# A change to a kernel

A Trainium2 kernel in Tile. Each change is traced through the code before it is run; then its result is given, and at the end why.

## The inputs

From the reference program:

~~~python
D_MODEL = 1024
BATCH = 1
SEQ = 512
DEPTH = 1
HEAD_DIM = 64
N_SB = 4
N_MOBA = 4
N_FOX = 4
N_DSA = 4
BRANCH_W = 4 * HEAD_DIM
N_BRANCH = 4
Q_BLOCK = 128
MOBA_BLOCK = 256
MOBA_TOPK = 3
MOBA_Q_CHUNK = 32
DSA_TOPK = 256
IDX_HEADS = 8
IDX_DIM = 32
T5_BUCKETS = 32
T5_MAX_DIST = 128
D_FF = 2816
CONV_W = 3
RMS_EPS = 1e-6
NEG_BIG = -1e30
IN_SIZES = (
    [BRANCH_W] * 3
    + [BRANCH_W] * 3
    + [BRANCH_W] * 3 + [N_FOX]
    + [BRANCH_W, HEAD_DIM, HEAD_DIM]
    + [IDX_HEADS * IDX_DIM, IDX_DIM, IDX_HEADS]
)
P_IN = int(sum(IN_SIZES))
IN_SPLITS = tuple(int(v) for v in np.cumsum(IN_SIZES)[:-1])
DEPTH_2 = 2
MIX_WIDTH = D_MODEL
N_GROUPS = 4
GROUP_WIDTH = MIX_WIDTH // N_GROUPS
EPS = 1e-6
ROPE_THETA = 10000.0
MLA_HEADS = 4
MLA_NOPE = 64
MLA_ROPE = 32
MLA_V = GROUP_WIDTH // MLA_HEADS
MLA_Q_LORA = 256
MLA_KV_LORA = 128
ATTN_BLOCK = 128
SG_HEADS = 4
SG_CHUNK = 128
SG_HALF = GROUP_WIDTH
HG_HEADS = 4
HG_KEY = 128
HG_VAL = GROUP_WIDTH // HG_HEADS
RET_QK = 64
def setup_inputs(seed=0):
    out = dict(first_inputs(seed))
    for name, value in second_inputs(seed + 1).items():
        if name != "x":
            out[name + "_2"] = value
    return out
def setup_inputs(seed=0):
    import zlib
    import numpy as np
    out = dict(_drawn_inputs(seed))
    spreads = {}
    factors = {}
    for name, (base, spread) in spreads.items():
        noise = np.random.default_rng([zlib.crc32(name.encode()), seed]).standard_normal(out[name].shape)
        drawn = base * np.exp(spread * noise) if base else spread * noise
        out[name] = __import__('jax').numpy.asarray(drawn.astype(out[name].dtype))
    for name, factor in factors.items():
        out[name] = (out[name] * factor).astype(out[name].dtype)
    return out
~~~

## The kernel

This version passes the check below. Parts that the changes do not touch are left out, as marked.

~~~python
import math
from contextlib import ExitStack, contextmanager
import numpy as np
import concourse.bass as bass
import concourse.tile as tile
from concourse import mybir
from concourse.bass import AP
F32 = mybir.dt.float32
F32R = mybir.dt.float32r
BF16 = mybir.dt.bfloat16
I32 = mybir.dt.int32
U32 = mybir.dt.uint32
AF = mybir.ActivationFunctionType
OP = mybir.AluOpType
AX = mybir.AxisListType
P = 128
T = 512
NT = 4
D = 1024
KD = 8
FF = 2816
KF = 22
NEG = -1e30
TAKEN = -3e38
def shape_constants():
# ... lines 26 to 74 left out
    for h in range(4):
        sel[h, h * 128:(h + 1) * 128] = -1
# ... lines 77 to 84 stand in the diff
class Stream:
    def __init__(self, gen, n, start, end, lane=""):
        self.gen, self.n, self.start, self.end, self.lane = gen, n, start, end, lane
# ... lines 88 to 93 stand in the diff
        nc = tc.nc
        pool = lambda **k: ctx.enter_context(tc.tile_pool(**k))
        self.cp = pool(name="cp", bufs=1)
        self.slots = {"H": 8, "X": 16, "T": 6}
        self.pools = dict.fromkeys(self.slots, pool(name="sp", bufs=1))
        self.rp = pool(name="rp", bufs=RAW)
        self.wp = pool(name="wp", bufs=SPL)
        self.tp = pool(name="tp", bufs=8)
        self.dp = pool(name="dp", bufs=1, space=bass.MemoryType.DRAM)
        self.n = 0
# ... lines 104 to 110 stand in the diff
        self.ones = cp.tile([P, 1], F32, name="ones")
        nc.vector.memset(self.ones, 1.0)
        self.mhalf = cp.tile([P, 16], F32, name="mhalf")
        nc.vector.memset(self.mhalf, -0.5)
        self.halfpi = cp.tile([P, 1], F32, name="halfpi")
        nc.vector.memset(self.halfpi, math.pi / 2)
        self.identb = cp.tile([P, P], BF16, name="identb")
        nc.vector.tensor_copy(self.identb, self.ident)
        self.identr = cp.tile([P, P], F32R, name="identr")
        nc.vector.tensor_copy(self.identr, self.ident)
    def push(self, gen, soon=False):
        w = Work(gen)
        self.queue.insert(1 if soon else len(self.queue), w)
# ... lines 124 to 155 stand in the diff
    PLACE = {"h": "H", "mix": "H", "xh": "X", "xl": "X", "mh": "X", "ml": "X", "uh": "U", "ul": "U",
             "qk": "W", "V": "W", "hq": "Q", "yh": "Y", "yl": "Y", "oh": "Y", "ol": "Y", "gate": "G"}
    SHORT = ("R", "sq", "g", "u", "hd", "cv", "rows", "out", "lv", "rst")
    def S(self, name="s", dt=F32):
        tag = self.PLACE.get(name, "T" if name in self.SHORT else "A" + self.lane)
        if tag not in self.slots:
            tag = "T"
        return self.pools[tag].tile([P, T], dt, name=self.nm(name), tag=tag, bufs=self.slots[tag])
    @contextmanager
    def phase(self, banks, **slots):
        pool = lambda **k: self.tc.tile_pool(name=self.nm("ph"), bufs=1, reuse_waits="tile", **k)
        with pool() as p, pool(space=bass.MemoryType.PSUM) as q:
            self.slots.update(slots)
            self.pools.update(dict.fromkeys(slots, p))
            self.banks, self.bank_pool = banks, q
            yield
        for t in slots:
            del self.slots[t], self.pools[t]
    def bank(self, tag, name):
        if tag not in self.banks:
            tag = "P" if tag[0] == "P" and "P" in self.banks else "W"
        return self.bank_pool.tile([P, T], F32, name=self.nm(name), tag="b" + tag, bufs=self.banks[tag])
# ... lines 178 to 184 stand in the diff
    def small(self, n, name="m"):
        return self.tp.tile([P, n], F32, name=self.nm(name), tag=f"t{n}")
    def copy(self, out, in_):
        self.flip ^= 1
        if self.flip:
            self.nc.scalar.activation(out, in_, AF.Copy)
        else:
            self.nc.vector.tensor_copy(out, in_)
    def split(self, src, hi, lo, scale=None):
        nc = self.nc
        if scale is None:
            nc.scalar.activation(hi, src, AF.Copy)
            nc.vector.tensor_tensor(lo, src, hi.bitcast(F32), op=OP.subtract)
        else:
            nc.scalar.activation(hi, src, AF.Copy, scale=scale)
            nc.vector.scalar_tensor_tensor(lo, src, scale, hi.bitcast(F32), op0=OP.mult, op1=OP.subtract)
# ... lines 201 to 206 stand in the diff
        for c0, n in segs:
            nc.sync.dma_start(rv[:, :, at:at + n],
                              W[k0 * P:(k0 + nk) * P, c0:c0 + n].rearrange("(k p) c -> p k c", p=P))
            at += n
        wh = self.wp.tile([P, 1024], F32R, name=self.nm("wh"), tag="wh")
        wl = self.wp.tile([P, 1024], F32R, name=self.nm("wl"), tag="wl")
        w = rep * ncol
        out = []
        for t in (wh, wl):
            out.append(t[:, :nk * w].rearrange("p (k c) -> p k c", k=nk))
        if rep == 1:
            self.split(raw[:, :nk * ncol], wh[:, :nk * w], wl[:, :nk * w])
        else:
# ... lines 220 to 225 stand in the diff
        step = max(1, min(K, 1024 // ncol))
        for k0 in range(0, K, step):
# ... lines 228 to 238 stand in the diff
        ps = [self.wps() for _ in range(nm)]
        for k0, nk, (h, l) in self.units(W, K, segs, rep):
            for j in range(nm):
                for k in range(nk):
# ... lines 243 to 249 stand in the diff
        shared = ncol <= 256
        if shared:
            ps = [self.wps() for _ in range(2)]
            ps = [ps[t // 2][:, (t % 2) * 256:(t % 2) * 256 + ncol] for t in range(NT)]
        else:
            ps = [self.wps()[:, :ncol] for _ in range(NT)]
        for k0, nk, (h, l) in self.units(W, K, segs):
            for t in range(NT):
                for k in range(nk):
                    s = slice(t * P, (t + 1) * P)
# ... lines 260 to 266 stand in the diff
        total = sum(ap.shape[0] for _, ap in parts)
        self.colt = self.cp.tile([P, total], F32, name="colt")
        self.col0 = {}
        at = 0
        groups = []
        for key, ap in parts:
            self.col0[key] = at
            r = 0
            while r < ap.shape[0]:
                g, o = divmod(at + r, P)
                n = min(P - o, ap.shape[0] - r)
                if g == len(groups):
                    groups.append([])
                groups[g].append((o, ap[r:r + n]))
                r += n
            at += ap.shape[0]
        for g, items in enumerate(groups):
            t = self.S("rows")
            rows = min(P, total - g * P)
# ... lines 286 to 290 left out
    def col(self, key, i=0):
        c = self.col0[key] + i
        return self.colt[:, c:c + 1]
    class Next:
        def __init__(self, net, gain, scales=(None,)):
            self.net, self.gain, self.scales = net, gain, scales
            self.hi, self.lo = [None] * KD, [None] * KD
            self.acc = [None] * len(scales)
        def add(self, k, t):
            net, nc = self.net, self.net.nc
            if self.gain is not None:
                self.hi[k], self.lo[k] = net.S("xh", F32R), net.S("xl", F32R)
                net.split(t, self.hi[k], self.lo[k], self.gain(k))
            for i, scale in enumerate(self.scales):
                sq = net.S("sq")
                if scale is None:
                    nc.scalar.activation(sq, t, AF.Square)
                else:
                    nc.scalar.activation(sq, t, AF.Square, scale=scale(k))
                if self.acc[i] is None:
# ... lines 311 to 323 stand in the diff
        nc = self.nc
        acc = None
        for t in tiles:
            sq = self.S(name)
            nc.scalar.activation(sq, t, AF.Square)
            if acc is None:
                acc = sq
            else:
                nc.vector.tensor_tensor(acc, acc, sq, op=OP.add)
        return acc
    def token_sums(self, accs):
        nc = self.nc
        p = self.ps()
        for i, acc in enumerate(accs):
            for t in range(NT):
                nc.tensor.matmul(p[:, i * NT + t:i * NT + t + 1], acc[:, t * P:(t + 1) * P], self.ones,
                                 start=True, stop=True)
        return p
    def rstd(self, p, n, width, eps=1e-6):
        nc = self.nc
        ms = self.small(n, "ms")
        nc.vector.tensor_scalar(ms, p, 1.0 / width, eps, op0=OP.mult, op1=OP.add)
        r = self.small(n, "r")
        nc.gpsimd.tensor_tensor(r, ms, self.mhalf[:, :n], op=OP.pow)
        return r
    def spread(self, r, name="R"):
        nc = self.nc
        hl = self.tp.tile([P, 4], F32R, name=self.nm("rh"), tag="rh"), self.tp.tile([P, 4], F32R, name=self.nm("rl"), tag="rl")
        self.split(r, *hl)
        p = self.ps()
        for t in range(NT):
            for i in range(2):
                nc.tensor.matmul(p[:, t * P:(t + 1) * P], hl[i][:, t:t + 1].to_broadcast([P, P]), self.identr,
                                 start=i == 0, stop=i == 1)
        R = self.S(name)
        nc.scalar.activation(R, p, AF.Copy)
        return R
    def to_ktiles(self, Y):
        nc = self.nc
        hi, lo = [], []
# ... lines 364 to 372 left out
    def load_x(self):
        nc, x = self.nc, self.a["x"]
        xin = [[self.S("xin") for _ in range(2)] for _ in range(NT)]
# ... lines 376 to 379 left out
    def enter(self, xin, key):
        nc = self.nc
        ss = self.small(8, "ss")
        for t in range(NT):
            for j in range(2):
                junk = self.S("junk")
                nc.scalar.activation(junk, xin[t][j], AF.Square, accum_out=ss[:, t * 2 + j:t * 2 + j + 1])
        s2 = self.small(4, "s2")
        v = ss.rearrange("p (t j) -> p t j", j=2)
        nc.vector.tensor_tensor(s2, v[:, :, 0], v[:, :, 1], op=OP.add)
        r = self.rstd(s2, NT, D)
        hi, lo = [], []
        self.xt = self.dp.tile([KD, P, T], F32, name="xt")
        for k in range(KD):
            p = self.ps()
            for t in range(NT):
                nc.tensor.transpose(p[:, t * P:(t + 1) * P], xin[t][k // 4][:, (k % 4) * P:(k % 4 + 1) * P], self.ident)
            a, b, c = self.S("xt"), self.S("xh", F32R), self.S("xl", F32R)
            nc.vector.tensor_copy(a, p)
            self.split(a, b, c, self.col(key, k))
# ... lines 400 to 406 stand in the diff
        nc.scalar.dma_start(tab[:32, :8], a["t5_bias"])
        th, tl = self.tp.tile([32, 8], F32R, name="tabh"), self.tp.tile([32, 8], F32R, name="tabl")
        self.split(tab[:32, :8], th, tl)
        cols = ((0, 512), (512, 128))
        oh = [self.S("oh") for _ in cols]
        ng = [self.S("ng") for _ in cols]
        ohr = []
        for i, (c0, n) in enumerate(cols):
            nc.scalar.dma_start(oh[i][:32, :n], a["buckets"][:, c0:c0 + n])
            ohr.append(self.S("ohr", F32R))
            nc.scalar.activation(ohr[i][:32, :n], oh[i][:32, :n], AF.Copy)
            nc.scalar.dma_start(ng[i][:, :n], a["future"][0:1, c0:c0 + n].to_broadcast([P, n]))
# ... lines 419 to 434 left out
    def first_consts(self):
# ... lines 436 to 444 left out
        self.causalb = self.cp.tile([P, P], BF16, name="causalb")
        self.nc.vector.tensor_copy(self.causalb, t[:, 3 * P:])
# ... lines 447 to 460 stand in the diff
        nc = self.nc
        def weights(t, h):
            n = (t + 1) * P
            p = self.ps()
            mm(h, t, p, n)
# ... lines 466 to 469 left out
            nm, sm = self.small(1, "nm"), self.small(1, "sm")
            if add is None:
# ... lines 472 to 493 left out
        for t in range(NT):
            for h in range(4):
                cur = weights(t, h)
                if last is not None:
                    values(*last)
                last = cur
                yield
        values(*last)
    def qk(self, q, k):
        def mm(h, t, p, n):
            rows = slice(64 * (h % 2), 64 * (h % 2) + 64)
# ... lines 505 to 524 stand in the diff
        def packed(s, t):
            return (t[0], t[1][:, :384], t[2][:, :256], t[1][:, 384:])[s]
        for pr in range(2):
            for hh in range(2):
                rows = slice(64 * hh, 64 * hh + 64)
                sp, wt = [None] * NT, [None] * NT
                sph, spl = [self.S("sph", F32R) for _ in range(3)], [self.S("spl", F32R) for _ in range(2)]
                spl.append(sph[2][:, 256:])
                wts = [self.S("wt") for _ in range(3)]
                for s in range(NT - 1, -1, -1):
                    n = T - s * P
                    p = self.ps()
                    nc.tensor.matmul(p[:, :n], k[pr][rows, s * P:(s + 1) * P], q[pr][rows, s * P:], start=True, stop=True)
# ... lines 538 to 572 left out
        nc.scalar.activation(e, e, AF.Exp, scale=-1.0)
# ... lines 574 to 598 left out
    def select_keys(self, iq, ik, iw, out):
        nc = self.nc
        for t in range(1, NT):
            n = (t + 1) * P
            acc = self.S("isc")
            for h in range(8):
                rows = slice(32 * (h % 4), 32 * (h % 4) + 32)
# ... lines 606 to 609 left out
                w = iw[:, t * 8 + h:t * 8 + h + 1]
                if h == 0:
                    nc.vector.tensor_scalar(acc[:, :n], e[:, :n], w, 0.0, op0=OP.mult, op1=OP.add)
                else:
                    nc.vector.scalar_tensor_tensor(acc[:, :n], e[:, :n], w, acc[:, :n], op0=OP.mult, op1=OP.add)
                yield
            nc.vector.tensor_tensor(acc[:, t * P:n], acc[:, t * P:n], self.causal, op=OP.add)
            oth = self.S("iso")
            for i in range(16):
                m8 = self.small(8, "m8")
                nc.vector.max(m8, acc[:, :n])
                nc.vector.match_replace(oth[:, :n], m8, acc[:, :n], TAKEN)
                acc, oth = oth, acc
# ... lines 623 to 637 stand in the diff
            def evac(j, p):
                m = mp * 4 + j
                if mixed[m] is None:
                    mixed[m] = self.S("mix")
                    nc.vector.scalar_tensor_tensor(mixed[m], G[m], 1.0, p, op0=OP.add, op1=OP.mult)
                else:
# ... lines 644 to 668 stand in the diff
        def ready(i, o, name):
            if keep is not None:
                keep(name, o)
# ... lines 672 to 678 stand in the diff
            o = [], []
            yield from self.stick_breaking(*qkv_sb, o)
            ready(0, o, "o_sb")
            self.t5_vectors()
            self.need(mb)
            q, k, V = qkv_mb
            z = [self.t5_tile(i) for i in range(4)]
            O = self.pair("O")
            yield from self.softmax_heads(self.qk(q, k), lambda hh, t: z[hh][:, 384 - P * t:512], value(V), O)
            ready(1, self.to_ktiles(O), "o_mb")
            self.need(fx)
            q, k, V = qkv_fx
# ... lines 691 to 724 left out
    def residual(self, W, K, xh, xl, h, factor=1.0, width=256, nxt=None):
        nc = self.nc
        for c0 in range(0, D, width):
            def evac(j, p):
                t = h[c0 // P + j]
                if factor == 1.0:
                    nc.vector.tensor_tensor(t, t, p, op=OP.add)
                else:
                    nc.vector.scalar_tensor_tensor(t, p, factor, t, op0=OP.mult, op1=OP.add)
                if nxt is not None:
                    nxt.add(c0 // P + j, t)
            yield from self.proj_a(W, K, [(c0, width)], xh, xl, evac)
# ... lines 737 to 748 stand in the diff
                def evac(j, p):
# ... lines 750 to 771 stand in the diff
        c0, c1 = self.col0["norm_final_g"], self.col0["ffn1_norm"]
        self.nc.vector.tensor_tensor(c, self.colt[:, c0:c0 + 8], self.colt[:, c1:c1 + 8], op=OP.mult)
# ... lines 774 to 796 stand in the diff
        for mp in range(11):
# ... lines 798 to 816 stand in the diff
    def layer_consts(self):
        t = self.S("layer")
# ... lines 819 to 855 left out
    def lower_bounds(self):
# ... lines 857 to 860 left out
        for l in range(2):
            self.lb.append(self.cp.tile([P, 4], F32, name=f"lb{l}"))
            self.omlb.append(self.cp.tile([P, 4], F32, name=f"omlb{l}"))
# ... lines 864 to 883 left out
    def gated_norm(self, O, gate, gain, centred):
# ... lines 885 to 888 left out
        if centred:
            mean = self.small(16, "gmean")
# ... lines 891 to 895 left out
        for t in range(NT):
            sq = self.S("osq")
            nc.gpsimd.tensor_tensor(sq[:, :256], O[t], O[t], op=OP.mult)
            nc.vector.tensor_reduce(ms[:, t * 4:t * 4 + 4], v(sq[:, :256]), axis=AX.X, op=OP.add)
        rs = self.rstd(ms, 16, 64)
        for t in range(NT):
            nc.gpsimd.tensor_tensor(gate[t], gate[t], gain, op=OP.mult)
# ... lines 903 to 918 stand in the diff
        nc.sync.dma_start(masks[:, :448], self.a["levels"])
        restart = [self.S("rst") for _ in range(2)]
        for i in range(2):
            nc.sync.dma_start(restart[i], self.a["restart"][:, i * T:(i + 1) * T])
        Of = [self.S("O") for _ in range(2)]
        O = [Of[t // 2][:, (t % 2) * 256:(t % 2 + 1) * 256] for t in range(NT)]
        for pr in range(2):
            (wf, F), (wq, Q) = env["f"][pr], env["q"][pr]
            self.need(wf, wq)
            K = []
            for j in range(2):
                h, f = pr * 2 + j, F[j]
                K.append(self.S("kk"))
# ... lines 932 to 947 left out
    def hgrn_head(self, h, kk, q, b64, b128, hv_work, Of, masks):
# ... lines 949 to 979 left out
        work, V = hv_work
# ... lines 981 to 1020 left out
    def retention(self, env, l, c):
        nc = self.nc
        (wq, q), (wk, k), (wv, V), (wg, G) = env["rq"], env["rk"], env["rv"], env["rg"]
# ... lines 1024 to 1031 left out
        for h in range(4):
            g = self.S("dec")
            nc.sync.dma_start(g, self.a["decay"][:, h * T:(h + 1) * T])
            rows = slice(64 * (h % 2), 64 * (h % 2) + 64)
# ... lines 1036 to 1055 left out
    def mla(self, env, l, c):
# ... lines 1057 to 1060 left out
        ms = self.small(8, "mms")
        nc.vector.tensor_scalar(ms[:, :4], p[:, :4], 1.0 / 256, 1e-6, op0=OP.mult, op1=OP.add)
        nc.vector.tensor_scalar(ms[:, 4:], p[:, 4:8], 1.0 / 128, 1e-6, op0=OP.mult, op1=OP.add)
        rr = self.small(8, "mr")
        nc.gpsimd.tensor_tensor(rr, ms, self.mhalf[:, :8], op=OP.pow)
        Rq, Rk = self.spread(rr[:, :4]), self.spread(rr[:, 4:])
        lh, ll = [], []
        for i in range(3):
            x, y = self.S("lh", F32R), self.S("ll", F32R)
            self.split(lat[i], x, y, self.col("mla_q_norm", 2 * l + i) if i < 2 else self.col("mla_kv_norm", l))
            lh.append(x)
            ll.append(y)
        cos, sin = self.load_rope(2), self.load_rope(3)
# ... lines 1074 to 1080 stand in the diff
            self.rotate(t, cos, sin, c["rot32"], rope)
            yield
        self.rotate(pe[0], cos, sin, c["rot32"], rope)
        wh, wl = self.wunit(a["mla_w_ukv_2"][l], 0, 1, [(0, 512)])
        V = self.pair("V")
        for h in range(4):
            p = self.ps()
            s = slice(h * P, (h + 1) * P)
            self.acc(p, wh[:, 0, s], wl[:, 0, s], lh[2], ll[2], True, True)
# ... lines 1090 to 1092 left out
            k.append(t)
# ... lines 1094 to 1100 left out
        def mm(h, t, p, n):
# ... lines 1102 to 1105 left out
    def spatial(self, env, l, c):
# ... lines 1107 to 1141 left out
        for h in range(4):
            p = self.ps()
            nc.tensor.matmul(p[:, :256], wt[h // 2][:, (h % 2) * P:(h % 2 + 1) * P], Vs[h // 2][:, (h % 2) * 256:(h % 2 + 1) * 256],
                             start=True, stop=True)
            b = self.col("sg_b_s", l * 4 + h)
# ... lines 1147 to 1149 left out
            yield
        env["yb"] = Y
    def mixer(self, h, l, norm, nxt, keep=None):
        with self.phase({"W": 2, "P1": 3, "P2": 3}, W=10, Q=8, Y=4, A1=MA, A2=MB):
            self.mixer_parts(h, l, norm, nxt, keep)
# ... lines 1155 to 1163 stand in the diff
        env["f"].append(tin(1696, name="hq"))
        env["q"].append(tin(1184, name="hq"))
        env["hg"] = rin(2208, AF.Silu)
        def more(at):
            if at == "half":
                env["rq"], env["rk"] = tin(2464, name="hq"), tin(2720, name="hq")
            elif at == "latent":
                env["rv"], env["rg"] = rin(2976, AF.Copy), rin(3232, AF.Silu)
            elif at == "all":
                env["u"], env["v"] = rin(416, AF.Gelu, name="hq"), rin(672, AF.Gelu, name="hq")
# ... lines 1174 to 1176 left out
        def part(name, y):
            y = self.to_ktiles(y)
            if keep is not None:
                keep(f"y{l}{name}", y)
            at = 256 * "abcd".index(name)
            left[0] -= 1
            self.push(self.residual(a["w_out_2"][l][at:at + 256], 2, *y, h, width=256, nxt=None if left[0] else nxt))
        def parts(*names):
            if not c:
                c.update(self.layer_consts())
            for name in names:
                yield from getattr(self, {"a": "mla", "b": "spatial", "c": "hgrn", "d": "retention"}[name])(env, l, c)
                part(name, env.pop("y" + name))
# ... lines 1190 to 1198 stand in the diff
            nc.sync.dma_start(pin[t], a["p_2"][l, 0, t * P:(t + 1) * P, :])
        ph, pl = self.to_ktiles(pin)
        for mp in range(4):
# ... lines 1202 to 1208 stand in the diff
                t = h[mp * 2 + j]
# ... lines 1210 to 1216 stand in the diff
        nc = self.nc
        if key is not None:
            r = self.rstd(self.token_sums(norm.acc)[:, :NT], NT, D)
            for k in range(KD):
                nc.scalar.activation(h[k], h[k], AF.Copy, scale=self.col(key, k))
        for t in range(NT):
            for j in range(2):
                p = self.ps()
# ... lines 1225 to 1227 left out
                if key is not None:
# ... lines 1229 to 1232 left out
    def load_columns(self):
# ... lines 1234 to 1236 left out
        self.columns([
            ("norm_mix_g", m(a["norm_mix_g"])), ("norm_ffn_g", m(a["norm_ffn_g"])), ("norm_final_g", v(a["norm_final_g"])),
# ... lines 1239 to 1244 left out
    def run(self, out):
        norm = self.next_norm("norm_ffn_g")
# ... lines 1247 to 1254 stand in the diff
        self.conv_ffn(h, norm, nxt)
        start = lambda n=nxt: self.between(h, n)
        for l in range(2):
            norm = self.next_norm("mix_norm", l)
            self.swiglu(h, start, "ffn1", l, norm)
# ... lines 1260 to 1269 stand in the diff
    "x", "norm_mix_g", "norm_ffn_g", "norm_final_g", "w_in", "fox_b_f", "t5_bias", "w_gate", "w_branch", "w_out",
    "w_up", "conv_w", "conv_b", "w_down", "p_2", "positions_2", "ffn1_norm_2", "ffn1_w_gate_2", "ffn1_w_up_2",
    "ffn1_w_down_2", "mix_norm_2", "w_in_2", "mla_q_norm_2", "mla_w_uq_2", "mla_kv_norm_2", "mla_w_ukv_2",
    "sg_ln_2", "sg_w_s_2", "sg_b_s_2", "hg_lb_logits_2", "hg_norm_2", "ret_norm_2", "w_out_2", "ffn2_norm_2",
    "ffn2_w_gate_2", "ffn2_w_up_2", "ffn2_w_down_2", "ple_norm_2", "ple_w_proj_2", "ple_w_gate_2", "final_norm_2",
]
def kernel(**inputs):
    import concourse.bacc as _bacc
    import concourse.tile as _tile
    from concourse.bass_utils import run_bass_kernel_spmd as _run
# ... lines 1280 to 1290 left out
~~~

## The check

Each version is built for the chip and then run in the instruction-level simulator with its race detector on. The run must end, and the outputs must be finite and agree with the reference within bounds. A version can fail by a data race, a semaphore race, a deadlock, NaN or inf, wrong values, a read of memory that it has not written, or a refusal by the build. The simulator fills memory that was never written with NaN and refuses most reads of bytes that still belong to an earlier tile. Tile gives a tile its slot at its first write; tiles of one tag take their slots in the order in which the code first writes them, while other ready work may be reordered; a deadlock over slots is found when the kernel is built. The race detector takes semaphore waits and drains, with what follows from them, as order. Queue order serves between TensorE's matmuls and transposes, except in the row-tile case below; on another engine it does not order a compute instruction's write after an earlier compute instruction's read, whatever the distance. It also counts as data races, when nothing orders them, two engines on one PSUM bank and 32-partition quadrant, reads included; two matmuls from different row tiles of one tiling mode into one bank and quadrant; and two Pool instructions in which different Q7 cores both read or both write the same 16 partitions, the cores being counted from each operand's start partition. A wait on an engine's compute instruction covers its earlier compute instructions. Most reads of SBUF or PSUM bytes last written under another tensor's name are refused, padding included.

## Change 1, to the kernel above

~~~diff
--- before.py
+++ after.py
@@ -77,8 +77,10 @@
     c["heads"] = sel
     return {k: np.ascontiguousarray(v.astype(f)) for k, v in c.items()}
 PASS = 0.2134 / 512
+LATE = 5.0, 10.0
 MA, MB = 15, 15
 RAW, SPL = 3, 3
+AHEAD, EVAC, BEHIND = 1000, -1000, 1000
 class Work:
     def __init__(self, gen):
         self.gen, self.done = gen, False
@@ -88,6 +90,9 @@
         self.at = 0.0
     def time(self):
         return self.start + (self.end - self.start) * self.at / self.n
+class Scale:
+    def __init__(self, R=None, r=None):
+        self.R, self.r = R, r
 class Net:
     def __init__(self, ctx, tc, a):
         self.tc, self.nc, self.a = tc, tc.nc, a
@@ -104,7 +109,12 @@
         self.flip = 0
         self.queue = []
         self.spent = 0.0
+        self.clock = 0.0
+        self.late = []
+        self.held = []
+        self.spare = []
         self.lane = ""
+        self.rank = None
         cp = self.cp
         self.ident = cp.tile([P, P], F32, name="ident")
         nc.sync.dma_start(self.ident, a["ident"])
@@ -124,32 +134,63 @@
         return w
     def step(self):
         w = self.queue[0]
+        own = self.tc.cur_priority
+        if self.rank is not None:
+            self.tc.cur_priority = self.rank
         try:
-            self.spent += next(w.gen)
+            t = next(w.gen)
+            self.spent += t
+            self.clock += t
+            self.run_late()
         except StopIteration:
             w.done = True
             self.queue.pop(0)
+        if self.rank is not None:
+            self.rank, self.tc.cur_priority = self.tc.cur_priority, own
+    def later(self, *items):
+        self.late += [(self.clock + t, f) for t, f in items]
+    def run_late(self, all=False):
+        while self.late and (all or self.clock >= self.late[0][0]):
+            self.late[0][1]()
+            self.late.pop(0)
+        if not self.late:
+            for evac, j, p in self.held:
+                evac(j, p)
+            self.held = []
+    def result(self, evac, j, p):
+        if self.late:
+            self.held.append((evac, j, p))
+        else:
+            evac(j, p)
     def need(self, *works):
         while not all(w.done for w in works):
             self.step()
+        if self.held:
+            self.run_late(True)
     def drain(self):
         while self.queue:
             self.step()
     def merge(self, streams, total, end):
         self.spent = 0.0
         live = list(streams)
+        tc = self.tc
+        for s in live:
+            s.rank = tc.cur_priority
+        self.rank = tc.cur_priority + EVAC
         while live:
             s = min(live, key=Stream.time)
             if self.queue and self.spent / total * end < s.time():
                 self.step()
                 continue
-            self.lane = s.lane
+            self.lane, tc.cur_priority = s.lane, s.rank
             try:
                 s.at += next(s.gen) or 1
             except StopIteration:
                 live.remove(s)
-            self.lane = ""
+            self.lane, s.rank = "", tc.cur_priority
         self.drain()
+        tc.cur_priority = max([self.rank] + [s.rank for s in streams])
+        self.rank = None
     def nm(self, s):
         self.n += 1
         return f"{s}{self.n}"
@@ -178,7 +219,7 @@
     def ps(self):
         return self.bank("P" + self.lane, "p")
     def wps(self):
-        return self.bank("W", "w")
+        return self.bank(self.spare.pop(0) if self.spare else "W", "w")
     def pair(self, name):
         t = [self.S(name) for _ in range(2)]
         return [t[i // 2][:, (i % 2) * 256:(i % 2 + 1) * 256] for i in range(4)]
@@ -201,6 +242,9 @@
     def wunit(self, W, k0, nk, segs, rep=1):
         nc = self.nc
         ncol = sum(n for _, n in segs)
+        own = self.tc.cur_priority
+        if self.rank is not None:
+            self.tc.cur_priority -= AHEAD
         raw = self.rp.tile([P, 1024], F32, name=self.nm("raw"), tag="raw")
         rv = raw[:, :nk * ncol].rearrange("p (k c) -> p k c", k=nk)
         at = 0
@@ -220,6 +264,7 @@
             v = [t[:, :nk * w].rearrange("p (k r c) -> p k r c", k=nk, r=rep) for t in (wh, wl)]
             for r in range(rep):
                 self.split(rv, v[0][:, :, r], v[1][:, :, r])
+        self.tc.cur_priority = own + 3
         return out
     def units(self, W, K, segs, rep=1):
         ncol = sum(n for _, n in segs) * rep
@@ -228,11 +273,15 @@
             nk = min(step, K - k0)
             yield k0, nk, self.wunit(W, k0, nk, segs, rep)
     def acc(self, out, wh, wl, xh, xl, first, last, swap=False, shared=False):
-        mm = self.nc.tensor.matmul
+        mm, tc = self.nc.tensor.matmul, self.tc
+        own = tc.cur_priority
+        if self.rank is not None:
+            tc.cur_priority += BEHIND
         prod = ((wh, xl), (wl, xh), (wh, xh))
         for i, (w, x) in enumerate(prod):
             l, r = (x, w) if swap else (w, x)
             mm(out, l, r, start=first and i == 0, stop=last and i == 2, skip_group_check=shared)
+        tc.cur_priority = own + 3
     def proj_a(self, W, K, segs, xh, xl, evac, rep=1, m=P):
         ncol = sum(n for _, n in segs) * rep
         nm = ncol // m
@@ -243,7 +292,7 @@
                     self.acc(ps[j][:m], h[:, k, j * m:(j + 1) * m], l[:, k, j * m:(j + 1) * m],
                              xh[k0 + k], xl[k0 + k], k0 + k == 0, k0 + k == K - 1)
                 if k0 + nk == K:
-                    evac(j, ps[j])
+                    self.result(evac, j, ps[j])
                 yield nk * 3 * T * PASS
     def proj_b(self, W, K, segs, xh, xl, evac):
         ncol = sum(n for _, n in segs)
@@ -260,7 +309,7 @@
                     self.acc(ps[t], h[:, k], l[:, k], xh[k0 + k][:, s], xl[k0 + k][:, s],
                              k0 + k == 0 and (not shared or t % 2 == 0), k0 + k == K - 1, swap=True, shared=shared)
                 if k0 + nk == K:
-                    evac(t, ps[t])
+                    self.result(evac, t, ps[t])
                 yield nk * 3 * ncol * PASS
     def columns(self, parts):
         nc = self.nc
@@ -311,13 +360,14 @@
                     self.acc[i] = sq
                 else:
                     nc.vector.tensor_tensor(self.acc[i], self.acc[i], sq, op=OP.add)
-        def finish(self):
+        def start(self):
             net = self.net
-            r = net.rstd(net.token_sums(self.acc)[:, :NT], NT, D)
-            return self.hi, self.lo, r, net.spread(r)
-        def ready(self):
-            hi, lo, _, R = self.finish()
-            return hi, lo, R
+            def rows():
+                self.r = net.rstd(net.token_sums(self.acc)[:, :NT], NT, D)
+            def tile():
+                self.R = net.spread(self.r)
+            net.later((LATE[0], rows), (LATE[1], tile))
+            return self
     def next_norm(self, key, l=0):
         return self.Next(self, lambda k: self.col(key, 8 * l + k))
     def sumsq(self, tiles, name="sq"):
@@ -400,7 +450,12 @@
             nc.scalar.dma_start(self.xt[k], a)
             hi.append(b)
             lo.append(c)
-        return hi, lo, r, self.spread(r)
+        x = Scale(r=r)
+        x.hi, x.lo = hi, lo
+        def tile():
+            x.R = self.spread(r)
+        self.later((LATE[0], tile))
+        return x
     def t5_vectors(self):
         nc, a = self.nc, self.a
         tab = self.S("tab")
@@ -447,14 +502,14 @@
         self.causal = t[:, 3 * P:]
         self.onesq = self.cp.tile([P, P], F32, name="onesq")
         self.nc.vector.memset(self.onesq, 1.0)
-    def to_tiles(self, R, scale, out, m=P, name="qk"):
+    def to_tiles(self, x, scale, out, m=P, name="qk"):
         nc = self.nc
         def evac(j, p):
             t = self.S(name)
             if scale == 1.0:
-                nc.vector.tensor_tensor(t[:m], p[:m], R[:m], op=OP.mult)
+                nc.vector.tensor_tensor(t[:m], p[:m], x.R[:m], op=OP.mult)
             else:
-                nc.vector.scalar_tensor_tensor(t[:m], p[:m], scale, R[:m], op0=OP.mult, op1=OP.mult)
+                nc.vector.scalar_tensor_tensor(t[:m], p[:m], scale, x.R[:m], op0=OP.mult, op1=OP.mult)
             out.append(t)
         return evac
     def softmax_heads(self, mm, add, V, O, masked=False):
@@ -505,20 +560,20 @@
             self.nc.tensor.matmul(p[:, :n], q[h // 2][rows, t * P:(t + 1) * P], k[h // 2][rows, :n],
                                   start=True, stop=True)
         return mm
-    def heads_in(self, W, c0, xh, xl, r, R, extra=0):
+    def heads_in(self, W, c0, x, extra=0):
         nc = self.nc
         q, k, V = [], [], []
         ex = self.small(NT * extra, "ex") if extra else None
         def evac(t, p):
             if t == 0:
                 V.extend(self.pair("V"))
-            nc.scalar.activation(V[t], p[:, :256], AF.Copy, scale=r[:, t:t + 1])
+            nc.scalar.activation(V[t], p[:, :256], AF.Copy, scale=x.r[:, t:t + 1])
             if extra:
-                nc.vector.tensor_scalar_mul(ex[:, t * extra:(t + 1) * extra], p[:, 256:256 + extra], r[:, t:t + 1])
+                nc.vector.tensor_scalar_mul(ex[:, t * extra:(t + 1) * extra], p[:, 256:256 + extra], x.r[:, t:t + 1])
         def work():
-            yield from self.proj_a(W, KD, [(c0, 256)], xh, xl, self.to_tiles(R, 0.125, q))
-            yield from self.proj_a(W, KD, [(c0 + 256, 256)], xh, xl, self.to_tiles(R, 1.0, k))
-            yield from self.proj_b(W, KD, [(c0 + 512, 256 + extra)], xh, xl, evac)
+            yield from self.proj_a(W, KD, [(c0, 256)], x.hi, x.lo, self.to_tiles(x, 0.125, q))
+            yield from self.proj_a(W, KD, [(c0 + 256, 256)], x.hi, x.lo, self.to_tiles(x, 1.0, k))
+            yield from self.proj_b(W, KD, [(c0 + 512, 256 + extra)], x.hi, x.lo, evac)
         return self.push(work()), q, k, V, ex
     def stick_breaking(self, q, k, V, o):
         nc = self.nc
@@ -623,15 +678,15 @@
                 yield
             nc.vector.tensor_scalar(oth[:, :n], acc[:, :n], -2e38, NEG, op0=OP.is_gt, op1=OP.mult)
             out[t] = oth
-    def gate(self, i, xh, xl, R, G):
+    def gate(self, i, x, G):
         nc, W = self.nc, self.a["w_gate"][0, i]
         for mp in range(4):
             def evac(j, p):
                 t = self.S("gate")
-                nc.vector.tensor_tensor(t, p, R, op=OP.mult)
+                nc.vector.tensor_tensor(t, p, x.R, op=OP.mult)
                 nc.scalar.activation(t, t, AF.Tanh, scale=0.5)
                 G.append(t)
-            yield from self.proj_a(W, KD, [(mp * 256, 256)], xh, xl, evac)
+            yield from self.proj_a(W, KD, [(mp * 256, 256)], x.hi, x.lo, evac)
     def branch(self, i, G, o, mixed):
         nc, W = self.nc, self.a["w_branch"][0, i]
         for mp in range(2):
@@ -644,25 +699,25 @@
                     nc.vector.scalar_tensor_tensor(G[m], G[m], 1.0, p, op0=OP.add, op1=OP.mult)
                     nc.gpsimd.tensor_tensor(mixed[m], mixed[m], G[m], op=OP.add)
             yield from self.proj_a(W, 2, [(mp * 512, 512)], *o, evac)
-    def first_mixer(self, xh, xl, r, R, nxt, keep=None):
+    def first_mixer(self, x, nxt, keep=None):
         nc, a = self.nc, self.a
         W = a["w_in"][0]
         iq, ik, dq, dk = [], [], [], []
         iw = self.small(32, "iw")
         dv = self.S("dv")
         def evac_v(t, p):
-            nc.scalar.activation(dv[:, t * 64:(t + 1) * 64], p[:, :64], AF.Copy, scale=r[:, t:t + 1])
-            nc.vector.tensor_scalar_mul(iw[:, t * 8:(t + 1) * 8], p[:, 64:72], r[:, t:t + 1])
-        self.push(self.proj_a(W, KD, [(2948, 32)], xh, xl, self.to_tiles(R, 1.0, ik), rep=4))
-        self.push(self.proj_a(W, KD, [(2692, 256)], xh, xl, self.to_tiles(R, 1.0, iq)))
-        index = self.push(self.proj_b(W, KD, [(2628, 64), (2980, 8)], xh, xl, evac_v))
-        sb, *qkv_sb, _ = self.heads_in(W, 0, xh, xl, r, R)
-        mb, *qkv_mb, _ = self.heads_in(W, 768, xh, xl, r, R)
+            nc.scalar.activation(dv[:, t * 64:(t + 1) * 64], p[:, :64], AF.Copy, scale=x.r[:, t:t + 1])
+            nc.vector.tensor_scalar_mul(iw[:, t * 8:(t + 1) * 8], p[:, 64:72], x.r[:, t:t + 1])
+        self.push(self.proj_a(W, KD, [(2948, 32)], x.hi, x.lo, self.to_tiles(x, 1.0, ik), rep=4))
+        self.push(self.proj_a(W, KD, [(2692, 256)], x.hi, x.lo, self.to_tiles(x, 1.0, iq)))
+        index = self.push(self.proj_b(W, KD, [(2628, 64), (2980, 8)], x.hi, x.lo, evac_v))
+        sb, *qkv_sb, _ = self.heads_in(W, 0, x)
+        mb, *qkv_mb, _ = self.heads_in(W, 768, x)
         G = [[] for _ in range(4)]
-        gates = [self.push(self.gate(0, xh, xl, R, G[0]))]
-        fx, *qkv_fx, f = self.heads_in(W, 1536, xh, xl, r, R, extra=4)
-        self.push(self.proj_a(W, KD, [(2308, 256)], xh, xl, self.to_tiles(R, 0.125, dq)))
-        ds = self.push(self.proj_a(W, KD, [(2564, 64)], xh, xl, self.to_tiles(R, 1.0, dk), rep=2))
+        gates = [self.push(self.gate(0, x, G[0]))]
+        fx, *qkv_fx, f = self.heads_in(W, 1536, x, extra=4)
+        self.push(self.proj_a(W, KD, [(2308, 256)], x.hi, x.lo, self.to_tiles(x, 0.125, dq)))
+        ds = self.push(self.proj_a(W, KD, [(2564, 64)], x.hi, x.lo, self.to_tiles(x, 1.0, dk), rep=2))
         self.first_consts()
         mixed = [None] * KD
         value = lambda V: lambda hh, s: V[s][:, hh * 64:hh * 64 + 64]
@@ -672,7 +727,7 @@
             self.need(gates[i])
             self.push(self.branch(i, G[i], o, mixed), soon=True)
             if i < 3:
-                gates.append(self.push(self.gate(i + 1, xh, xl, R, G[i + 1])))
+                gates.append(self.push(self.gate(i + 1, x, G[i + 1])))
         sel = [None] * NT
         def attention():
             self.need(sb)
@@ -737,12 +792,11 @@
     def conv_ffn(self, h, norm, nxt):
         nc, a = self.nc, self.a
         with self.phase({"W": 8}, U=44):
-            xh, xl, _, R = norm.finish()
-            self.conv_hidden(h, xh, xl, R, nxt)
-    def conv_hidden(self, h, xh, xl, R, nxt):
-        nc, a = self.nc, self.a
+            self.conv_hidden(h, norm.start(), nxt)
+    def conv_hidden(self, h, x, nxt):
+        nc = self.nc
         uh, ul = [], []
-        W = a["w_up"][0]
+        W = self.a["w_up"][0]
         for mp in range(11):
             res = {}
             for part in range(2):
@@ -750,22 +804,22 @@
                     m = mp * 2 + j
                     c = part * KF + m
                     t, u = self.S("hd"), self.S("cv")
-                    nc.vector.tensor_tensor(t, p, R, op=OP.mult)
+                    nc.vector.tensor_tensor(t, p, x.R, op=OP.mult)
                     nc.scalar.activation(u, t, AF.Identity, bias=self.col("conv_b", c), scale=self.col("conv_w", 88 + c))
                     nc.vector.scalar_tensor_tensor(u[:, 1:], t[:, :T - 1], self.col("conv_w", 44 + c), u[:, 1:], op0=OP.mult, op1=OP.add)
                     nc.vector.scalar_tensor_tensor(u[:, 2:], t[:, :T - 2], self.col("conv_w", c), u[:, 2:], op0=OP.mult, op1=OP.add)
                     res[part, j] = u
-                self.push(self.proj_a(W, KD, [(part * FF + mp * 256, 256)], xh, xl, evac))
+                self.push(self.proj_a(W, KD, [(part * FF + mp * 256, 256)], x.hi, x.lo, evac))
                 self.drain()
             for j in range(2):
                 g, u = res[0, j], res[1, j]
                 nc.scalar.activation(g, g, AF.Gelu)
                 nc.gpsimd.tensor_tensor(u, u, g, op=OP.mult)
-                x, y = self.S("uh", F32R), self.S("ul", F32R)
-                self.split(u, x, y)
-                uh.append(x)
-                ul.append(y)
-        self.push(self.residual(a["w_down"][0], KF, uh, ul, h, nxt=nxt))
+                a, b = self.S("uh", F32R), self.S("ul", F32R)
+                self.split(u, a, b)
+                uh.append(a)
+                ul.append(b)
+        self.push(self.residual(self.a["w_down"][0], KF, uh, ul, h, nxt=nxt))
         self.drain()
     def next_between(self):
         c = self.cp.tile([P, 8], F32, name="cc")
@@ -774,23 +828,25 @@
         return self.Next(self, lambda k: c[:, k:k + 1], (None, lambda k: self.col("norm_final_g", k)))
     def between(self, h, norm):
         nc = self.nc
-        p = self.token_sums(norm.acc)
-        r1 = self.rstd(p[:, :NT], NT, D)
-        sq = self.small(4, "sq")
-        nc.vector.tensor_tensor(sq, r1, r1, op=OP.mult)
-        nc.vector.tensor_tensor(sq, p[:, NT:2 * NT], sq, op=OP.mult)
-        r2 = self.rstd(sq, NT, D)
-        rr = self.small(4, "rr")
-        nc.vector.tensor_tensor(rr, r1, r2, op=OP.mult)
-        RR, R1 = self.spread(rr), self.spread(r1)
-        for k, t in enumerate(h):
-            nc.vector.scalar_tensor_tensor(t, t, self.col("norm_final_g", k), R1, op0=OP.mult, op1=OP.mult)
-        return norm.hi, norm.lo, RR
+        def rows():
+            p = self.token_sums(norm.acc)
+            norm.r1 = self.rstd(p[:, :NT], NT, D)
+            sq = self.small(4, "sq")
+            nc.vector.tensor_tensor(sq, norm.r1, norm.r1, op=OP.mult)
+            nc.vector.tensor_tensor(sq, p[:, NT:2 * NT], sq, op=OP.mult)
+            norm.r = self.small(4, "rr")
+            nc.vector.tensor_tensor(norm.r, norm.r1, self.rstd(sq, NT, D), op=OP.mult)
+        def tile():
+            norm.R = self.spread(norm.r)
+            R1 = self.spread(norm.r1)
+            for k, t in enumerate(h):
+                nc.vector.scalar_tensor_tensor(t, t, self.col("norm_final_g", k), R1, op0=OP.mult, op1=OP.mult)
+        self.later((LATE[0], rows), (LATE[1], tile))
+        return norm
     def swiglu(self, h, norm, which, l, nxt):
         with self.phase({"W": 8}, U=44):
-            xh, xl, R = norm()
-            self.swiglu_hidden(h, xh, xl, R, which, l, nxt)
-    def swiglu_hidden(self, h, xh, xl, R, which, l, nxt):
+            self.swiglu_hidden(h, norm(), which, l, nxt)
+    def swiglu_hidden(self, h, x, which, l, nxt):
         nc, a = self.nc, self.a
         Wg, Wu, Wd = (a[f"{which}_w_{n}_2"][l] for n in ("gate", "up", "down"))
         uh, ul = [], []
@@ -798,19 +854,19 @@
             g = []
             def evac_g(j, p):
                 t = self.S("g")
-                nc.vector.tensor_tensor(t, p, R, op=OP.mult)
+                nc.vector.tensor_tensor(t, p, x.R, op=OP.mult)
                 nc.scalar.activation(t, t, AF.Silu)
                 g.append(t)
             def evac_u(j, p):
                 u = self.S("u")
-                nc.vector.tensor_tensor(u, p, R, op=OP.mult)
+                nc.vector.tensor_tensor(u, p, x.R, op=OP.mult)
                 nc.vector.tensor_tensor(u, u, g[j], op=OP.mult)
-                x, y = self.S("uh", F32R), self.S("ul", F32R)
-                self.split(u, x, y)
-                uh.append(x)
-                ul.append(y)
-            self.push(self.proj_a(Wg, KD, [(mp * 256, 256)], xh, xl, evac_g))
-            self.push(self.proj_a(Wu, KD, [(mp * 256, 256)], xh, xl, evac_u))
+                hi, lo = self.S("uh", F32R), self.S("ul", F32R)
+                self.split(u, hi, lo)
+                uh.append(hi)
+                ul.append(lo)
+            self.push(self.proj_a(Wg, KD, [(mp * 256, 256)], x.hi, x.lo, evac_g))
+            self.push(self.proj_a(Wu, KD, [(mp * 256, 256)], x.hi, x.lo, evac_u))
             self.drain()
         self.push(self.residual(Wd, KF, uh, ul, h, 0.5, nxt=nxt))
         self.drain()
@@ -903,16 +959,16 @@
             nc.vector.tensor_tensor(v(O[t]), v(O[t]), b(rs, t), op=OP.mult)
             nc.gpsimd.tensor_tensor(O[t], O[t], gate[t], op=OP.mult)
         return O
-    def rows_in(self, W, c0, xh, xl, r, func, out, name="V"):
+    def rows_in(self, W, c0, x, func, out, name="V"):
         nc = self.nc
         def evac(t, p):
             if t == 0:
                 out.extend(self.pair(name))
-            nc.scalar.activation(out[t], p, func, scale=r[:, t:t + 1])
-        return self.push(self.proj_b(W, KD, [(c0, 256)], xh, xl, evac)), out
-    def tiles_in(self, W, c0, xh, xl, R, m=P, n=256, name="qk"):
+            nc.scalar.activation(out[t], p, func, scale=x.r[:, t:t + 1])
+        return self.push(self.proj_b(W, KD, [(c0, 256)], x.hi, x.lo, evac)), out
+    def tiles_in(self, W, c0, x, m=P, n=256, name="qk"):
         out = []
-        return self.push(self.proj_a(W, KD, [(c0, n)], xh, xl, self.to_tiles(R, 1.0, out, m, name), m=m)), out
+        return self.push(self.proj_a(W, KD, [(c0, n)], x.hi, x.lo, self.to_tiles(x, 1.0, out, m, name), m=m)), out
     def hgrn(self, env, l, c):
         nc = self.nc
         masks = self.S("lv")
@@ -1074,7 +1130,7 @@
         rope = slice(64, 96)
         q, k = [], []
         queries = self.push(self.proj_a(a["mla_w_uq_2"][l], 2, [(0, 384)], lh[:2], ll[:2],
-                                        self.to_tiles(Rq, 96 ** -0.5, q, 96, "mq"), m=96))
+                                        self.to_tiles(Scale(Rq), 96 ** -0.5, q, 96, "mq"), m=96))
         yield
         self.need(queries)
         for t in q:
@@ -1155,9 +1211,10 @@
     def mixer_parts(self, h, l, norm, nxt, keep):
         nc, a = self.nc, self.a
         W = a["w_in_2"][l]
-        xh, xl, r, R = norm.finish()
-        tin = lambda c0, **k: self.tiles_in(W, c0, xh, xl, R, **k)
-        rin = lambda c0, func, **k: self.rows_in(W, c0, xh, xl, r, func, [], **k)
+        x = norm.start()
+        self.spare = ["W", "W", "P1", "P2"]
+        tin = lambda c0, **k: self.tiles_in(W, c0, x, **k)
+        rin = lambda c0, func, **k: self.rows_in(W, c0, x, func, [], **k)
         env = {"f": [tin(1440, name="hq")], "q": [tin(928, name="hq")]}
         env["hv"] = rin(1952, AF.Copy)
         env["cq"], env["ckv"], env["pe"] = tin(0), tin(256, n=128), tin(320, n=96, m=96)
@@ -1190,9 +1247,8 @@
         self.merge([Stream(parts("c"), 34, 0.05, 0.8, "1"), Stream(parts("a", "d", "b"), 50, 0.3, 0.95, "2")], 180.0, 1.0)
     def ple(self, h, l, norm, nxt):
         with self.phase({"W": 4, "P": 4}, Y=4, A=8):
-            xh, xl, _, R = norm.finish()
-            self.ple_terms(h, l, xh, xl, R, nxt)
-    def ple_terms(self, h, l, xh, xl, R, nxt):
+            self.ple_terms(h, l, norm.start(), nxt)
+    def ple_terms(self, h, l, x, nxt):
         nc, a = self.nc, self.a
         pin = self.pair("pin")
         for t in range(NT):
@@ -1202,7 +1258,7 @@
             g = []
             def evac_g(j, p):
                 t = self.S("g")
-                nc.vector.tensor_tensor(t, p, R, op=OP.mult)
+                nc.vector.tensor_tensor(t, p, x.R, op=OP.mult)
                 nc.scalar.activation(t, t, AF.Tanh, scale=0.5)
                 g.append(t)
             def evac_p(j, p):
@@ -1210,7 +1266,7 @@
                 nc.vector.scalar_tensor_tensor(g[j], g[j], 1.0, p, op0=OP.add, op1=OP.mult)
                 nc.vector.scalar_tensor_tensor(t, g[j], 0.5, t, op0=OP.mult, op1=OP.add)
                 nxt.add(mp * 2 + j, t)
-            self.push(self.proj_a(a["ple_w_gate_2"][l], KD, [(mp * 256, 256)], xh, xl, evac_g))
+            self.push(self.proj_a(a["ple_w_gate_2"][l], KD, [(mp * 256, 256)], x.hi, x.lo, evac_g))
             self.push(self.proj_a(a["ple_w_proj_2"][l], 2, [(mp * 256, 256)], ph, pl, evac_p))
             self.drain()
     def store(self, h, out, norm=None, key=None):
@@ -1247,8 +1303,7 @@
         with self.phase({"W": 4, "P": 4}, W=14, G=8, Y=4, A=19):
             xin = self.load_x()
             self.load_columns()
-            xh, xl, r, R = self.enter(xin, "norm_mix_g")
-            h = self.first_mixer(xh, xl, r, R, norm)
+            h = self.first_mixer(self.enter(xin, "norm_mix_g"), norm)
             self.rope_tables(self.layer_consts())
             self.lower_bounds()
         nxt = self.next_between()
@@ -1260,10 +1315,10 @@
             nxt = self.next_norm("ffn2_norm", l)
             self.mixer(h, l, norm, nxt)
             norm = self.next_norm("ple_norm", l)
-            self.swiglu(h, nxt.ready, "ffn2", l, norm)
+            self.swiglu(h, nxt.start, "ffn2", l, norm)
             nxt = self.next_norm("ffn1_norm", 1) if l == 0 else self.Next(self, None)
             self.ple(h, l, norm, nxt)
-            start = nxt.ready
+            start = nxt.start
         with self.phase({"W": 8}):
             self.store(h, out, nxt, "final_norm")
 _INS = [
~~~

### Trace

1. The diff in order.
- New constants `LATE = 5.0, 10.0`, `AHEAD`, `EVAC`, `BEHIND`, and class `Scale`, a holder for `R` and `r`.
- `Net` gains `clock`, `late`, `held`, `spare`, `rank`.
- `step` adds each yielded time to `clock` and calls `run_late`. `later`, `run_late`, `result` are new. `need` flushes held items.
- `merge` keeps a scheduler priority per stream.
- `wps` takes its bank tag from `self.spare` first, else "W".
- `wunit` and `acc` move `cur_priority` up or down.
- `proj_a` and `proj_b` call `self.result` instead of `evac`.
- `finish`/`ready` become `start`, which defers the token sums (PSUM bank, `ms`, `r`) and the spread (PSUM bank, `R` in tag T).
- `enter` and `between` defer likewise.
- Callers pass `x` and read `x.R`, `x.r` inside evacuations.
- `mixer_parts` calls `norm.start()` and sets `self.spare = ["W", "W", "P1", "P2"]`.
- `ple`, `swiglu`, `conv_ffn`, `run` follow the new signatures.

2. Time per step. `proj_a` yields `nk * 3 * T * PASS` with PASS = 0.2134/512. For 256 columns `step = 1024 // 256 = 4`, so nk = 4 and each yield is 12 * 0.2134 = 2.5608. K = 8 and two j give four yields: clock +2.56, +5.12, +7.68, +10.24. The "rows" item at +5 runs after the second yield, the "tile" item at +10 after the fourth.

3. First mixer. Banks are {"W": 4, "P": 4}. Does `x.R` exist before its first reader? The first queued work is `ik` with rep=4: ncol = 128, nm = 1, nk = 8, one yield of 5.12. Its evacuation meets `self.late` non-empty and is appended to `held`. Then clock 5.12 >= 5 runs `tile`, which sets `x.R`; `late` becomes empty and the held evacuation runs. The spread takes tag "P" (present in these banks), apart from the W bank of `ik`. `r` was made in `enter`. In order.

4. `conv_ffn`, {"W": 8}. The first projection takes two W tiles. At +5.12 `rows` calls `ps()`: "P" is absent from the banks, so it is W, a third of 8. The results of j = 0 and j = 1 are held. At +10.24 `tile` takes a fourth W bank, then both held evacuations run. `drain` does not flush, but 10.2432 >= 10 means that nothing is left at its end, so `res[0, j]` exists. Closed by the count of four banks against eight.

5. `swiglu` with `between`, {"W": 8}. `rows` takes one W tile, `tile` takes two (RR and R1), beside the two accumulators: five of eight. `evac_g` fills `g` before `evac_u` reads `g[j]`, since the held list is emptied at the end of the Wg projection. The rescale of `h` by R1 is emitted before the `residual` that adds into `h`. The accumulators `norm.acc` in tag T stay live until `rows`; no evacuation takes a T tile in that span, because evacuations are held. Closed.

6. The mixer. `self.phase({"W": 2, "P1": 3, "P2": 3}, ...)` gives W two slots only. `x = norm.start()` queues `rows` at +5 and `tile` at +10. The first push is `tin(1440, name="hq")`, a `proj_a` of 256 columns. The preceding `swiglu` drained the queue, so this is `queue[0]`.

7. Which lane is set when it starts? `merge` has stream starts 0.05 and 0.3. With `self.spent = 0.0`, `s` is the stream with time 0.05, and `self.spent / total * end` = 0 < 0.05, so `self.step()` runs before `self.lane = s.lane`. The lane is "". The test stays true at 2.56/180 = 0.014, 5.12/180 = 0.028 and 7.68/180 = 0.043. So all four steps of this projection run with lane "", and neither stream has run yet.

8. Which banks? `ps = [self.wps() for _ in range(nm)]` with nm = 2 pops `spare`: "W", "W". `bank` finds "W" in `self.banks`, so both accumulators use tag `bW` with bufs=2. The two slots are now full. "P1" and "P2" stay in `spare` for the next projection.

9. The second yield brings +5.12: `rows` calls `net.token_sums`, whose `p = self.ps()` is `self.bank("P" + self.lane, "p")` with lane "", so "P". The line `tag = "P" if tag[0] == "P" and "P" in self.banks else "W"` finds no "P" among {"W", "P1", "P2"} and gives "W". The token-sum tile is therefore the third tile of tag `bW`, and its first write, the ones-matmul, needs a slot that one of the two accumulators releases.

10. When do these release? The accumulators' only readers are the `to_tiles` evacuations: `nc.vector.tensor_tensor(t[:m], p[:m], x.R[:m], op=OP.mult)`. `x.R` is written by `spread(self.r)`, `self.r` by `rstd` of the token-sum tile. So token sums wait for a W slot; the slot waits for the evacuation; the evacuation waits for R; R waits for the token sums.

11. Could something break the ring? Could the token sums be scheduled ahead of the accumulators? Tiles of one tag are first written in code order, and both accumulators are written by the first two steps, before `rows` is called; the priority offsets cannot swap them. Could an early evacuation help? It needs R in any case, held or not. Could the spread land elsewhere? It is a fourth `bW` tile under the same fallback. P1 and P2 have six empty banks, but no code routes a lane "" `ps()` to them. The old code called `norm.finish()` before any projection, so its W tiles were released by `rstd` and the `R` copy first; that ordering left with the removed lines.

12. Other places. `ple` has {"W": 4, "P": 4}: deferred tiles go to P and do not meet the W accumulators. `Scale(Rq)` in `mla` sets R, which `to_tiles` reads. In `heads_in` and `rows_in`, `x.r` is read when the evacuation is emitted, after `rows`. The priority moves alter scheduling only; Tile still derives dependencies from accesses. No separate fault appears here.

13. Weighing. The one fault found is the ring of steps 8 to 10: two slots of `bW`, both occupied by accumulators that need a value computed through a third `bW` tile. It does not depend on timing, since the code order of tag `bW` fixes it, and slot deadlocks are found when the kernel is built, before values or races can be observed. The forecast is a deadlock at the first mixer of layer 0.

Verdict before the run: it deadlocks (chance of passing: 5 in 100).

### Result

The version deadlocked.

~~~text
DeadlockException: Deadlock detected!
Tile p1993_10033 (needed by I-10034, InstMatmult from kernel.py::389) is waiting for a slot of tag 'bW' of pool 'ph1987' (bufs=2); all of that tag's slots are held by w1988_10001, w1989_10002.
Tile wh2061_10420 (needed by I-10422, InstActivation from kernel.py::237) is waiting for a slot of tag 'wh' of pool 'wp' (bufs=3); all of that tag's slots are held by wh2036_10222, wh2045_10302, wh2055_10377.
Tile raw2095_10597 (needed by I-10598, InstDMACopy from kernel.py::252) is waiting for a slot of tag 'raw' of pool 'rp' (bufs=3); all of that tag's slots are held by raw2060_10418, raw2076_10497, raw2086_10550.
If the tiles on a line above must be live at the same time, raise bufs= for their tag or give some of them another tag.
  line 1342, in kernel: with _tile.TileContext(nc) as tc, ExitStack() as ctx:
~~~

## Trying a fix

Steps 8 to 10 found this ring: `p1993_10033` is the token-sum tile, `w1988_10001` and `w1989_10002` are the two accumulators, and `bufs=2` is `"W": 2`. The `wh` and `raw` lines follow from it. A lane-less `ps()` needs an attention bank, which `bank` can choose.

~~~diff
--- before.py
+++ after.py
@@ -215,5 +215,5 @@
     def bank(self, tag, name):
         if tag not in self.banks:
-            tag = "P" if tag[0] == "P" and "P" in self.banks else "W"
+            tag = next((t for t in ("P", "P2") if tag[0] == "P" and t in self.banks), "W")
         return self.bank_pool.tile([P, T], F32, name=self.nm(name), tag="b" + tag, bufs=self.banks[tag])
     def ps(self):
~~~

In the mixer the token sums and the spread now take `bP2`, so neither waits for an accumulator. The second projection adds one `bP2` tile, three against three slots, before stream 2 starts. Phases with "P" or only "W" keep their tags. What remains is a fault hidden behind the deadlock: slot order in tag T or `t4`, or a late value in a left-out part. The printed code gives no such case, so passing is likely. Chance of passing: 85 in 100.

The patched version passed the check.

The run confirms the ring and that no second deadlock, race or wrong value stood behind it in the check; the patched version was not run on a chip. The patch cures the fault for the check and keeps the deferral and `spare`. It gives up some room: in the mixer a `ps()` with an empty lane now shares the three `bP2` slots with stream 2. By the count of slots P1 would likely serve too, which no run tested.

## Why change 1 failed

The rule is Tile's: a tag has `bufs` slots, handed out in the order of first writes, and a slot comes free only when all accesses to its tile, the readers included, are done. A tile through which a value is produced may not need a slot that only tiles waiting for that value can free; it may share their tag where a slot is left over. Before the change `norm.finish()` produced `R` ahead of the first `wps()`, so the same fallback to W was harmless.

On a chip. The build stops while the instructions are being ordered, so no program exists and nothing reaches a chip.

The trace in hindsight. Steps 6 to 11 decided it and hold: two `bW` slots, the empty lane, the fallback to W and the dependence on R. The numbers recount: 12 * 0.2134 = 2.5608 per yield, 5.12 at the second, 10.24 at the fourth, and 0.014, 0.028 and 0.043 all lie under 0.05. In step 5 two accumulators and three late tiles make five of eight. Step 12's "after `rows`" does not fit `heads_in`, whose `x.r` is made at once in `enter`, as step 3 says; the order holds all the same. Step 12 also leans on lines left out of `mla` and on Tile's dependencies; the patched version keeps that code and passed. The trace named no second fault, and the run showed none.

To carry over. When work that produces a value is moved behind work whose evacuation needs it, resolve the bank tag of each deferred tile, fallback included, in every phase, and count that tag's slots against the accumulators still waiting for the value.
